# A change to a kernel

A Trainium2 kernel in Tile for eight cores. Each change is traced through the code before it is run; then its result is given, and at the end why.

## The inputs

From the reference program:

~~~python
D_MODEL = 1024
BATCH = 1
SEQ = 512
DEPTH = 1
N_ATTN_HEADS = 8
HEAD_DIM = 64
ATTN_WIDTH = N_ATTN_HEADS * HEAD_DIM
MOBA_BLOCK = 256
MOBA_TOPK = 3
MOBA_Q_BLOCK = 64
N_SGU_GROUPS = 8
SGU_GROUP_DIM = 64
SGU_WIDTH = N_SGU_GROUPS * SGU_GROUP_DIM
SGU_CHUNK = 128
D_FF = 2816
CONV_WIDTH = 3
N_MOD = 6
EPS = 1e-6
IN_WIDTH = 3 * ATTN_WIDTH + 2 * SGU_WIDTH + 2 * D_MODEL
kernel_name = 'hybrid_moba_gmlp_convffn_adaln'
_drawn_inputs = setup_float32
def setup_float32(seed: int = 0) -> dict:
    key = jax.random.key(0)
    ks = jax.random.split(key, 18)
    def nrm(k, shape, scale):
        return jax.random.normal(k, shape, jnp.float32) * scale
    L = DEPTH
    return {
        'x': nrm(ks[0], (BATCH, SEQ, D_MODEL), 1.0),
        'c': nrm(ks[1], (BATCH, D_MODEL), 1.0),
        'w_mod': nrm(ks[2], (L, D_MODEL, N_MOD * D_MODEL), 0.5 * D_MODEL ** -0.5),
        'b_mod': nrm(ks[3], (L, N_MOD * D_MODEL), 0.02),
        'g_mix': 1.0 + nrm(ks[4], (L, D_MODEL), 0.05),
        'w_in': nrm(ks[5], (L, D_MODEL, IN_WIDTH), D_MODEL ** -0.5),
        'g_sgu': 1.0 + nrm(ks[6], (L, SGU_WIDTH), 0.05),
        'w_sgu_s': nrm(ks[7], (L, N_SGU_GROUPS, SGU_CHUNK, SGU_CHUNK), SGU_CHUNK ** -0.5),
        'b_sgu_s': 1.0 + nrm(ks[8], (L, N_SGU_GROUPS, SGU_CHUNK), 0.1),
        'w_attn_br': nrm(ks[9], (L, ATTN_WIDTH, D_MODEL), ATTN_WIDTH ** -0.5),
        'w_sgu_br': nrm(ks[10], (L, SGU_WIDTH, D_MODEL), SGU_WIDTH ** -0.5),
        'w_out': nrm(ks[11], (L, D_MODEL, D_MODEL), D_MODEL ** -0.5),
        'g_ffn': 1.0 + nrm(ks[12], (L, D_MODEL), 0.05),
        'w_up': nrm(ks[13], (L, D_MODEL, 2 * D_FF), D_MODEL ** -0.5),
        'w_conv': nrm(ks[14], (L, CONV_WIDTH, 2 * D_FF), CONV_WIDTH ** -0.5),
        'b_conv': nrm(ks[15], (L, 2 * D_FF), 0.02),
        'w_down': nrm(ks[16], (L, D_FF, D_MODEL), D_FF ** -0.5),
        'g_final': 1.0 + nrm(ks[17], (D_MODEL,), 0.05),
    }
def setup_float32(seed=0):
    import zlib
    import numpy as np
    out = dict(_drawn_inputs(seed))
    spreads = {}
    factors = {'b_mod': 2.904,
     'g_mix': 6.102,
     'g_sgu': 8.0,
     'b_sgu_s': 5.113,
     'g_ffn': 4.069,
     'b_conv': 8.0}
    for name, (base, spread) in spreads.items():
        noise = np.random.default_rng([zlib.crc32(name.encode()), seed]).standard_normal(out[name].shape)
        drawn = base * np.exp(spread * noise) if base else spread * noise
        out[name] = jnp.asarray(drawn.astype(out[name].dtype))
    for name, factor in factors.items():
        out[name] = (out[name] * factor).astype(out[name].dtype)
    return out
def setup_inputs():
    return {k: jnp.asarray(v).astype(jnp.bfloat16) for k, v in setup_float32(0).items()}
~~~

## The kernel

This version passes the check below.

~~~python
import concourse.bass as bass
from concourse.libnrt import PhysicalAddress, get_dma_mask_from_physical, logical_to_physical_core_id
from concourse import mybir
BF = mybir.dt.bfloat16
F32 = mybir.dt.float32
ACT = mybir.ActivationFunctionType
ALU = mybir.AluOpType
AX = mybir.AxisListType
SEQ8 = ("core_a", "core_b", "hbm")
EPS = 1e-6
NEG = -1e30
SYNC = mybir.DependencyInfo(mybir.DependencyClass.Sync, mybir.DependencyReason.DATA)
BLK = [(0, 128), (128, 128), (256, 96)]
def input_shard_spec():
    return {
        "x": (None, SEQ8, None),
        "c": (None, SEQ8),
        "w_mod": (None, SEQ8, None),
        "w_down": (None, SEQ8, None),
        "g_sgu": (None, SEQ8),
        "w_sgu_s": (None, SEQ8, None, None),
        "b_sgu_s": (None, SEQ8, None),
    }
def kernel(tc, ins, outs):
    nc = tc.nc
    V, S, G, T, P = nc.vector, nc.scalar, nc.gpsimd, nc.tensor, nc.sync
    x, c, w_mod, b_mod, g_mix = ins["x"], ins["c"], ins["w_mod"], ins["b_mod"], ins["g_mix"]
    w_in, g_sgu, w_sgu, b_sgu = ins["w_in"], ins["g_sgu"], ins["w_sgu_s"], ins["b_sgu_s"]
    w_ab, w_sb, w_out, g_ffn = ins["w_attn_br"], ins["w_sgu_br"], ins["w_out"], ins["g_ffn"]
    w_up, w_conv, b_conv, w_down, g_fin = ins["w_up"], ins["w_conv"], ins["b_conv"], ins["w_down"], ins["g_final"]
    out = outs[0]
    from contextlib import ExitStack
    es = ExitStack()
    cp = es.enter_context(tc.sbuf_pool(name="cp", bufs=1))
    psp = es.enter_context(tc.psum_pool(name="psp", bufs=8))
    def sb(shape, dt, name):
        return cp.tile(shape, dt, name=name)
    def ps(dt=F32, name="mm"):
        return psp.tile([128, 512 if dt == F32 else 1024], dt, name=name, tag="mm")
    E = mybir.EngineType
    es.enter_context(tc.manual_schedule(engines={E.PE, E.Activation, E.DVE, E.SP, E.Pool}))
    def gate(load, inst):
        tc.add_manual_dep(load.ins, inst.ins.name, SYNC, reason="keep the DMA queues free for the exchange")
        return load
    c_sb = sb([128, 1], BF, "c_sb")
    x_sb = sb([64, 1024], BF, "x_sb")
    wmod = sb([128, 6144], BF, "wmod")
    vec_sb = sb([48, 128], BF, "vec_sb")
    gmx_sb = sb([8, 128], BF, "gmx_sb")
    gff_sb = sb([8, 128], BF, "gff_sb")
    win = sb([128, 8, 576], BF, "win")
    P.dma_start(out=x_sb[:], in_=x[0, :, :])
    S.dma_start(out=c_sb[:], in_=c[0, :].rearrange("(p o) -> p o", o=1))
    S.preload_act_table(ACT.Gelu_apprx_tanh)
    P.dma_start(out=wmod[:, 0:2048], in_=w_mod[0, :, 0:2048])
    S.dma_start(out=vec_sb[:], in_=b_mod[0, :].rearrange("(j p) -> j p", p=128))
    pid = nc.sync.partition_id()
    def load_win(dst, col, n):
        return P.dma_start(out=win[:, :, dst:dst + n],
                           in_=w_in[0, :, bass.ds(pid * n + col, n)].rearrange("(c p) n -> p c n", p=128))
    load_win(0, 0, 64)
    load_win(64, 512, 64)
    P.dma_start(out=gmx_sb[:], in_=g_mix[0, :].rearrange("(j p) -> j p", p=128))
    idf = sb([128, 128], F32, "idf")
    idb = sb([128, 128], BF, "idb")
    ones = sb([128, 128], BF, "ones")
    zer = sb([128, 512], BF, "zer")
    mskN = sb([128, 128], BF, "mskN")
    mskT = sb([128, 128], BF, "mskT")
    mhalf = sb([128, 4], F32, "mhalf")
    epsT = sb([128, 1], F32, "epsT")
    qT = sb([128, 512], BF, "qT"); kT = sb([128, 512], BF, "kT")
    vaug = sb([128, 4, 65], BF, "vaug")
    m16 = sb([128, 16], F32, "m16")
    esel = sb([128, 4, 64], BF, "esel")
    pair = sb([128, 128], F32, "pair")
    G.memset(idf[:], 0.0)
    G.affine_select(out=idf[:], in_=idf[:], compare_op=ALU.not_equal, fill=1.0, base=0, pattern=[[-1, 128]], channel_multiplier=1)
    V.memset(zer[:], 0.0)
    V.memset(ones[:], 1.0)
    V.memset(mhalf[:], -0.5)
    V.memset(epsT[:], EPS)
    V.memset(qT[64:128, :], 0.0)
    V.memset(kT[64:128, :], 0.0)
    V.memset(vaug[:], 1.0)
    V.memset(esel[:], 0.0)
    G.memset(mskN[:], 0.0)
    G.affine_select(out=mskN[:], in_=mskN[:], compare_op=ALU.is_ge, fill=NEG, base=0, pattern=[[-1, 128]], channel_multiplier=1)
    G.memset(mskT[:], 0.0)
    G.affine_select(out=mskT[:], in_=mskT[:], compare_op=ALU.is_ge, fill=NEG, base=0, pattern=[[1, 128]], channel_multiplier=-1)
    def warm(n):
        pwm = ps()
        for _ in range(n):
            T.matmul(pwm[:], lhsT=zer[:, 0:128], rhs=zer[:], start=True, stop=True, skip_group_check=True)
    modA_s = sb([128, 16], F32, "modA_s"); modA_d = sb([128, 8, 16], F32, "modA_d")
    modB_s = sb([128, 24], F32, "modB_s"); modB_d = sb([128, 8, 24], F32, "modB_d")
    modC_s = sb([128, 8], F32, "modC_s"); modC_d = sb([128, 8, 8], F32, "modC_d")
    xn_s = [sb([128, 256], BF, f"xn_s{i}") for i in range(2)]
    xn_d = [sb([128, 8, 256], BF, f"xn_d{i}") for i in range(2)]
    ss_s = sb([128, 4], F32, "ss_s"); ss_d = sb([128, 8, 4], F32, "ss_d")
    gt_s = sb([128, 2, 512], BF, "gt_s"); gt_d = sb([128, 8, 2, 64], BF, "gt_d")
    at_s = sb([128, 512], BF, "at_s"); at_d = sb([128, 8, 64], BF, "at_d")
    h2_s = [sb([128, 256], BF, f"h2_s{i}") for i in range(2)]
    h2_d = [sb([128, 8, 256], BF, f"h2_d{i}") for i in range(2)]
    y_s = [sb([128, 1024], BF, f"y_s{i}") for i in range(4)]
    y_d = [sb([128, 1024], BF, f"y_d{i}") for i in range(4)]
    o_s = sb([128, 512], BF, "o_s"); o_d = sb([128, 8, 512], BF, "o_d")
    cc = es.enter_context(tc.collective(
        replica_groups=[list(range(8))], sems=15,
        shared_outs=[t[:] for t in (modA_d, modB_d, modC_d, *xn_d, ss_d, gt_d, at_d, *h2_d, *y_d, o_d)]))
    nsem = [0]
    def gather(d, s):
        sem = cc.sems[nsem[0]]; nsem[0] += 1
        inc = cc.remote_dma_broadcast_einops(d, s, remote_sem=sem, repeat="R p f -> S p R f")
        cc.wait_inc(sem, inc, acquire=[d])
    def a2a(d, s, pat="R p (S s) -> S p R s"):
        sem = cc.sems[nsem[0]]; nsem[0] += 1
        inc = cc.remote_dma_broadcast_einops(d, s, remote_sem=sem, rearrange=pat)
        cc.wait_inc(sem, inc, acquire=[d])
    warm(5)
    sqx = sb([64, 1024], BF, "sqx"); ssx = sb([64, 2], F32, "ssx"); rsx = sb([64, 1], F32, "rsx")
    tnh = sb([128, 1], F32, "tnh"); chalf = sb([128, 1], F32, "chalf"); cact = sb([128, 1], BF, "cact")
    V.tensor_scalar(chalf[:], c_sb[:], 0.5, None, ALU.mult)
    S.activation(tnh[:], c_sb[:], ACT.Tanh, scale=0.5)
    V.scalar_tensor_tensor(sqx[:, 512:1024], x_sb[:, 512:1024], 1.0, x_sb[:, 512:1024], ALU.mult, ALU.mult, accum_out=ssx[:, 1:2])
    S.activation(sqx[:, 0:512], x_sb[:, 0:512], ACT.Square, accum_out=ssx[:, 0:1])
    V.scalar_tensor_tensor(cact[:], tnh[:], 1.0, chalf[:], ALU.add, ALU.mult)
    ssq = sb([64, 1], F32, "ssq")
    V.tensor_tensor(ssq[:], ssx[:, 0:1], ssx[:, 1:2], ALU.add)
    V.tensor_scalar(ssq[:], ssq[:], 1.0 / 1024, EPS, ALU.mult, ALU.add)
    V.tensor_copy(idb[:], idf[:])
    G.tensor_tensor(rsx[:], ssq[:], mhalf[0:64, 0:1], ALU.pow)
    xn = sb([64, 1024], BF, "xn")
    def mod_mm(j0, n):
        pm = ps()
        for j in range(n):
            T.matmul(pm[:, j:j + 1], lhsT=wmod[:, (j0 + j) * 128:(j0 + j + 1) * 128], rhs=cact[:],
                     start=(j == 0), stop=True, skip_group_check=True)
        return pm
    vec = sb([128, 56], F32, "vec")
    b8 = sb([128, 48], F32, "b8")
    vt = ps(BF)
    T.transpose(vt[:, 0:48], vec_sb[:], idb[0:48, 0:48])
    pmA = mod_mm(0, 16)
    pt = [ps(BF) for _ in range(2)]
    for h in range(2):
        V.tensor_scalar(xn[:, 512 * h:512 * h + 512], x_sb[:, 512 * h:512 * h + 512], rsx[:], None, ALU.mult)
        for k in range(4):
            kk = 4 * h + k
            T.transpose(pt[h][:, k * 64:k * 64 + 64], xn[:, kk * 128:kk * 128 + 128], idb[0:64, 0:64])
    S.activation(vec[:, 0:48], vt[:, 0:48], ACT.Copy)
    V.tensor_copy(xn_s[0][:], pt[0][:, 0:256])
    last_xn = S.activation(xn_s[1][:], pt[1][:, 0:256], ACT.Copy)
    V.tensor_scalar(b8[:], vec[:, 0:48], 0.125, None, ALU.mult)
    V.tensor_tensor(modA_s[:], pmA[:, 0:16], b8[:, 0:16], ALU.add)
    gather(xn_d[0][:], xn_s[0][:])
    gather(modA_d[:], modA_s[:])
    gather(xn_d[1][:], xn_s[1][:])
    mA = sb([128, 16], F32, "mA")
    mB = sb([128, 24], F32, "mB")
    mC = sb([128, 8], F32, "mC")
    wbr = sb([128, 8, 1024], BF, "wbr")
    wo = sb([128, 8, 1024], BF, "wo")
    def load_wbr(i, q):
        p0, w = ((0, w_ab), (64, w_sb))[i]
        return P.dma_start(out=wbr[p0:p0 + 64, :, 512 * q:512 * q + 512],
                           in_=w[0, :, 512 * q:512 * q + 512].rearrange("(r p) n -> p r n", p=64))
    gate(load_win(128, 2048, 64), last_xn)
    load_win(192, 1536, 64)
    load_win(256, 1024, 64)
    load_win(320, 2560, 256)
    wsg = sb([128, 128], BF, "wsg")
    bsg = sb([128, 1], BF, "bsg")
    gsg = sb([128, 64], BF, "gsg")
    P.dma_start(out=wsg[:], in_=w_sgu[0, 0, :, :])
    P.dma_start(out=bsg[:], in_=b_sgu[0, 0, :].rearrange("(p o) -> p o", o=1))
    P.dma_start(out=gsg[:], in_=g_sgu[0:1, :].broadcast_to([128, 64]))
    P.dma_start(out=gff_sb[:], in_=g_ffn[0, :].rearrange("(j p) -> j p", p=128))
    load_wbr(0, 0)
    pt2 = ps(BF)
    for k in range(8):
        T.transpose(pt2[:, k * 64:k * 64 + 64], x_sb[:, k * 128:k * 128 + 128], idb[0:64, 0:64])
    pg1 = ps(BF)
    T.transpose(pg1[:, 0:8], gmx_sb[:], idb[0:8, 0:8])
    V.tensor_copy(vec[:, 48:56], pg1[:, 0:8])
    xT = sb([128, 8, 64], F32, "xT")
    S.activation(xT[:].rearrange("p a b -> p (a b)"), pt2[:, 0:512], ACT.Copy)
    V.tensor_reduce(m16[:], idb[:].rearrange("p (r i) -> p i r", i=16), AX.X, ALU.add)
    V.tensor_tensor(pair[:, 0:64], idf[:, 0:64], idf[:, 64:128], ALU.add)
    V.tensor_copy(pair[:, 64:128], pair[:, 0:64])
    for t in range(4):
        V.tensor_copy(esel[:, t, 16 * t:16 * t + 16], m16[:])
    V.tensor_reduce(mA[:], modA_d[:].rearrange("p r f -> p f r"), AX.X, ALU.add)
    A1 = sb([128, 8], F32, "A1")
    V.scalar_tensor_tensor(A1[:], mA[:, 8:16], 1.0, vec[:, 48:56], ALU.add, ALU.mult)
    hT = sb([128, 8, 512], BF, "hT")
    for k in range(8):
        xnv = xn_d[k // 4][:].rearrange("p r (c s) -> p c r s", c=4)[:, k % 4]
        hk = hT[:, k].rearrange("p (r s) -> p r s", r=8)
        if k in (2, 5, 7):
            S.activation(hk, xnv, ACT.Identity, scale=A1[:, k:k + 1], bias=mA[:, k:k + 1])
        else:
            V.tensor_scalar(hk, xnv, A1[:, k:k + 1], mA[:, k:k + 1], ALU.mult, ALU.add)
    warm(5)
    pq = ps(); pk = ps()
    for i, k in enumerate((0, 1, 2, 3, 4, 6, 5, 7)):
        T.matmul(pq[0:64, :], lhsT=win[:, k, 0:64], rhs=hT[:, k], start=(i == 0), stop=(i == 7))
        T.matmul(pk[64:128, :], lhsT=win[:, k, 64:128], rhs=hT[:, k], start=(i == 0), stop=(i == 7))
    S.activation(qT[0:64, :], pq[0:64, :], ACT.Copy, scale=0.125)
    V.tensor_copy(kT[0:64, :], pk[64:128, :])
    def nat(p, t, w, c0, n, st):
        for k in range(8):
            T.matmul(p[:, w:w + n], lhsT=hT[:, k, t * 128:t * 128 + 128], rhs=win[:, k, c0:c0 + n],
                     start=(k == 0 and st), stop=(k == 7), skip_group_check=True)
    gvu = sb([128, 4, 128], F32, "gvu")
    sqv = sb([128, 4, 64], F32, "sqv")
    negm = sb([128, 4], F32, "negm")
    dg = sb([128, 512], BF, "dg")
    pS = {}
    for i in (3, 2, 1, 0):
        pS[i] = ps()
        n = (i + 1) * 128
        T.matmul(pS[i][:, 0:n], lhsT=qT[:, i * 128:n], rhs=kT[:, 0:n], start=True, stop=False, skip_group_check=True)
        T.matmul(pS[i][:, i * 128:n], lhsT=idb[:], rhs=mskN[:], start=False, stop=True, skip_group_check=True)
    for i in (3, 2, 1, 0):
        V.tensor_reduce(negm[:, i:i + 1], pS[i][:, 0:(i + 1) * 128], AX.X, ALU.max, negate=True)
    pv = [ps() for _ in range(2)]
    for t in range(4):
        nat(pv[t // 2], t, (t % 2) * 128, 128, 128, t % 2 == 0)
    for i in (3, 2):
        S.activation(dg[:, i * 128:i * 128 + 128], idb[:], ACT.Copy, scale=negm[:, i:i + 1])
    S.activation(gvu[:, 0:2], pv[0][:, 0:256].rearrange("p (t n) -> p t n", t=2), ACT.Gelu_apprx_tanh)
    for i in (1, 0):
        S.activation(dg[:, i * 128:i * 128 + 128], idb[:], ACT.Copy, scale=negm[:, i:i + 1])
    S.activation(gvu[:, 2:4], pv[1][:, 0:256].rearrange("p (t n) -> p t n", t=2), ACT.Gelu_apprx_tanh)
    S.preload_act_table(ACT.Exp)
    for t in range(4):
        last_ss = V.scalar_tensor_tensor(sqv[:, t], gvu[:, t, 0:64], 1.0, gvu[:, t, 0:64], ALU.mult, ALU.mult, accum_out=ss_s[:, t:t + 1])
    gather(ss_d[:], ss_s[:])
    PT = sb([128, 4, 512], BF, "PT")
    for kt in (3, 2, 1, 0):
        o = kt * 128
        pT = ps()
        T.matmul(pT[:, o:512], lhsT=kT[:, o:o + 128], rhs=qT[:, o:512], start=True, stop=False, skip_group_check=True)
        T.matmul(pT[:, o:512], lhsT=ones[:], rhs=dg[:, o:512], start=False, stop=False, skip_group_check=True)
        T.matmul(pT[:, o:o + 128], lhsT=idb[:], rhs=mskT[:], start=False, stop=True, skip_group_check=True)
        S.activation(PT[:, kt, o:512], pT[:, o:512], ACT.Exp)
    pvv = ps()
    for t in range(4):
        nat(pvv, t, t * 64, 256, 64, t == 0)
    V.tensor_copy(vaug[:, :, 0:64], pvv[:, 0:256].rearrange("p (t n) -> p t n", t=4))
    wsgT = sb([128, 128], BF, "wsgT")
    gff = sb([128, 8], F32, "gff")
    pw = ps(BF)
    T.transpose(pw[:, 0:128], wsg[:], idb[:])
    T.transpose(pw[:, 128:136], gff_sb[:], idb[0:8, 0:8])
    V.tensor_copy(wsgT[:], pw[:, 0:128])
    V.tensor_copy(gff[:], pw[:, 128:136])
    G.affine_select(out=wsgT[:], in_=wsgT[:], compare_op=ALU.is_ge, fill=0.0, base=0, pattern=[[1, 128]], channel_multiplier=-1)
    pg = [ps() for _ in range(2)]
    def gate_mm(g, ks):
        for k in ks:
            T.matmul(pg[g][:], lhsT=win[:, k, 320 + 128 * g:448 + 128 * g], rhs=hT[:, k], start=(k == 0), stop=(k == 7))
    gate_mm(0, range(8))
    S.activation(gt_s[:, 0], pg[0][:], ACT.Tanh, scale=0.5)
    gate(load_wbr(1, 0), last_ss)
    load_wbr(0, 1)
    comb = sb([128, 4, 128], BF, "comb")
    po = ps()
    for i in range(4):
        for kt in range(i + 1):
            T.matmul(po[:, i * 65:i * 65 + 65], lhsT=PT[:, kt, i * 128:i * 128 + 128], rhs=vaug[:, kt],
                     start=(i == 0 and kt == 0), stop=(kt == i), skip_group_check=True)
    pov = po[:, 0:260].rearrange("p (t n) -> p t n", t=4)
    rec = sb([128, 4, 1], F32, "rec")
    ssr = sb([128, 4], F32, "ssr"); rsv = sb([128, 4], F32, "rsv")
    V.tensor_reduce(ssr[:], ss_d[:].rearrange("p r f -> p f r"), AX.X, ALU.add)
    V.tensor_scalar(ssr[:], ssr[:], 1.0 / 512, EPS, ALU.mult, ALU.add)
    G.tensor_tensor(rsv[:], ssr[:], mhalf[:], ALU.pow)
    vsn = sb([128, 4, 64], BF, "vsn")
    for t in range(4):
        V.scalar_tensor_tensor(vsn[:, t], gvu[:, t, 0:64], rsv[:, t:t + 1], gsg[:], ALU.mult, ALU.mult)
    pmx = ps()
    T.matmul(pmx[:, 0:256], lhsT=wsgT[:], rhs=vsn[:].rearrange("p t n -> p (t n)"), start=True, stop=True)
    V.reciprocal(rec[:], pov[:, :, 64:65])
    last_cmb = V.tensor_tensor(comb[:, :, 0:64], pov[:, :, 0:64], rec[:].broadcast_to([128, 4, 64]), ALU.mult)
    V.scalar_tensor_tensor(comb[:, :, 64:128], pmx[:, 0:256].rearrange("p (t n) -> p t n", t=4), bsg[:], gvu[:, :, 64:128], ALU.add, ALU.mult)
    gate_mm(1, range(4))
    psg = ps(BF)
    for t in range(4):
        T.transpose(psg[:, t * 128:t * 128 + 128], comb[:, t], idb[:])
    V.tensor_scalar(at_s[:], psg[:, 0:512], 0.5, None, ALU.mult)
    a2a(at_d[:], at_s[:])
    gate_mm(1, range(4, 8))
    S.activation(gt_s[:, 1], pg[1][:], ACT.Tanh, scale=0.5)
    S.preload_act_table(ACT.Abs_reciprocal_sqrt)
    a2a(gt_d[:], gt_s[:], "R p g (S s) -> S p R g s")
    gate(load_wbr(1, 1), last_cmb)
    wup = sb([128, 8, 704], BF, "wup")
    wdn = sb([128, 3, 1024], BF, "wdn")
    cv = sb([8, 352], BF, "cv")
    gfb = sb([128, 512], BF, "gfb")
    def load_wo(q):
        P.dma_start(out=wo[:, 2 * q:2 * q + 2], in_=w_out[0, 256 * q:256 * q + 256, :].rearrange("(r p) n -> p r n", p=128))
    def load_wup(kh, h):
        return P.dma_start(out=wup[:, 4 * kh:4 * kh + 4, 352 * h:352 * h + 352],
                           in_=w_up[0, 512 * kh:512 * kh + 512, bass.ds(pid * 352 + 2816 * h, 352)].rearrange("(c p) n -> p c n", p=128))
    load_wo(0)
    load_wo(1)
    P.dma_start(out=wmod[:, 2048:5120], in_=w_mod[0, :, 2048:5120])
    load_wo(2)
    load_wo(3)
    P.dma_start(out=wmod[:, 5120:6144], in_=w_mod[0, :, 5120:6144])
    for h in range(2):
        P.dma_start(out=cv[4 * h:4 * h + 3, :], in_=w_conv[0, :, bass.ds(pid * 352 + 2816 * h, 352)])
        P.dma_start(out=cv[4 * h + 3:4 * h + 4, :], in_=b_conv[0:1, bass.ds(pid * 352 + 2816 * h, 352)])
    for kh in range(2):
        for h in range(2):
            load_wup(kh, h)
    warm(3)
    mT = sb([128, 8, 64], BF, "mT")
    m1 = sb([128, 8, 64], BF, "m1")
    m2 = sb([128, 8, 64], BF, "m2")
    pa = [ps() for _ in range(2)]
    pb = [ps() for _ in range(2)]
    ga = gt_d[:, 0:4].rearrange("p r g s -> p (r g) s")
    gs = gt_d[:, 4:8].rearrange("p r g s -> p (r g) s")
    for h in range(2):
        for cb in range(4):
            col = (4 * h + cb) * 128
            for r in range(8):
                st = (cb == 0 and r == 0)
                T.matmul(pa[h][:, cb * 64:cb * 64 + 64], lhsT=wbr[0:64, r, col:col + 128], rhs=at_d[0:64, r], start=st, stop=(r == 7), skip_group_check=True)
                T.matmul(pb[h][:, cb * 64:cb * 64 + 64], lhsT=wbr[64:128, r, col:col + 128], rhs=at_d[64:128, r], start=st, stop=(r == 7), skip_group_check=True)
        hs = slice(4 * h, 4 * h + 4)
        V.scalar_tensor_tensor(m1[:, hs], ga[:, hs], 1.0, pa[h][:, 0:256].rearrange("p (c s) -> p c s", c=4), ALU.add, ALU.mult)
        V.scalar_tensor_tensor(m2[:, hs], gs[:, hs], 1.0, pb[h][:, 0:256].rearrange("p (c s) -> p c s", c=4), ALU.add, ALU.mult)
        V.tensor_tensor(mT[:, hs], m1[:, hs], m2[:, hs], ALU.add)
    pmB = mod_mm(16, 24)
    V.tensor_tensor(modB_s[:], pmB[:, 0:24], b8[:, 16:40], ALU.add)
    gather(modB_d[:], modB_s[:])
    V.tensor_reduce(mB[:], modB_d[:].rearrange("p r f -> p f r"), AX.X, ALU.add)
    A2 = sb([128, 8], F32, "A2")
    V.scalar_tensor_tensor(A2[:], mB[:, 16:24], 1.0, gff[:], ALU.add, ALU.mult)
    x2 = sb([128, 8, 64], F32, "x2")
    sq2 = sb([128, 8, 64], BF, "sq2")
    x2A = sb([128, 8, 64], F32, "x2A")
    pw2 = [ps() for _ in range(2)]
    for kh in range(2):
        for h in range(2):
            for cb in range(4):
                col = (4 * h + cb) * 128
                for k in range(4 * kh, 4 * kh + 4):
                    T.matmul(pw2[h][:, cb * 64:cb * 64 + 64], lhsT=wo[:, k, col:col + 128], rhs=mT[:, k],
                             start=(cb == 0 and k == 0), stop=(k == 7), skip_group_check=True)
    dgf = sb([128, 1024], F32, "dgf")
    onf = sb([128, 128], F32, "onf")
    gbc = sb([128, 1024], F32, "gbc")
    V.memset(onf[:], 1.0)
    pss = ps()
    for h in range(2):
        hs = slice(4 * h, 4 * h + 4)
        for cb in range(4):
            b = 4 * h + cb
            V.scalar_tensor_tensor(x2[:, b], pw2[h][:, cb * 64:cb * 64 + 64], mB[:, b:b + 1], xT[:, b], ALU.mult, ALU.add)
        S.activation(sq2[:, hs], x2[:, hs], ACT.Square)
        for cb in range(4):
            b = 4 * h + cb
            T.matmul(pss[:, 0:64], lhsT=ones[:], rhs=sq2[:, b], start=(b == 0), stop=(b == 7))
        V.tensor_tensor(x2A[:, hs], x2[:, hs], A2[:, hs].unsqueeze(2).broadcast_to([128, 4, 64]), ALU.mult)
    pmC = mod_mm(40, 8)
    rs2 = sb([128, 64], F32, "rs2")
    S.activation(rs2[:], pss[:, 0:64], ACT.Abs_reciprocal_sqrt, scale=1.0 / 1024, bias=epsT[:])
    S.preload_act_table(ACT.Silu)
    h2t = sb([128, 8, 64], F32, "h2t")
    for h in range(2):
        hs = slice(4 * h, 4 * h + 4)
        V.tensor_tensor(h2t[:, hs], x2A[:, hs], rs2[:].unsqueeze(1).broadcast_to([128, 4, 64]), ALU.mult)
        last_h2 = V.tensor_tensor(h2_s[h][:].rearrange("p (c s) -> p c s", c=4), h2t[:, hs],
                                  mB[:, 8 + 4 * h:12 + 4 * h].unsqueeze(2).broadcast_to([128, 4, 64]), ALU.add)
        gather(h2_d[h][:], h2_s[h][:])
    V.tensor_tensor(modC_s[:], pmC[:, 0:8], b8[:, 40:48], ALU.add)
    gather(modC_d[:], modC_s[:])
    gate(P.dma_start(out=wdn[:, 0:2], in_=w_down[0, 0:256, :].rearrange("(b p) n -> p b n", p=128)), last_h2)
    P.dma_start(out=wdn[0:96, 2], in_=w_down[0, 256:352, :])
    for h in range(2):
        P.dma_start(out=gfb[64 * h:64 * h + 64, :], in_=g_fin[512 * h:512 * h + 512].rearrange("(o n) -> o n", o=1).broadcast_to([64, 512]))
    cvT = sb([128, 3, 8], F32, "cvT")
    pc = ps(BF)
    for b, (o, n) in enumerate(BLK):
        T.transpose(pc[0:n, b * 8:b * 8 + 8], cv[:, o:o + n], idb[0:8, 0:8])
    S.activation(cvT[:, 0:2].rearrange("p b f -> p (b f)"), pc[:, 0:16], ACT.Copy)
    S.activation(cvT[0:96, 2], pc[0:96, 16:24], ACT.Copy)
    pF = ps()
    for cb in range(8):
        hp = 64 * (cb // 4)
        T.matmul(pF[hp:hp + 64, (cb % 4) * 128:(cb % 4) * 128 + 128], lhsT=x2[:, cb], rhs=idf[:],
                 start=(cb % 4 == 0), stop=False, skip_group_check=True)
    V.tensor_reduce(mC[:], modC_d[:].rearrange("p r f -> p f r"), AX.X, ALU.add)
    for cb in range(8):
        V.tensor_scalar(dgf[:, cb * 128:cb * 128 + 128], idf[:], mC[:, cb:cb + 1], None, ALU.mult)
    for h in range(2):
        pgb = ps()
        T.matmul(pgb[:], lhsT=onf[:], rhs=dgf[:, 512 * h:512 * h + 512], start=True, stop=True)
        S.activation(gbc[:, 512 * h:512 * h + 512], pgb[:], ACT.Copy)
    wdg = sb([128, 3, 1024], BF, "wdg")
    for b, (o, n) in enumerate(BLK):
        G.tensor_tensor(wdg[0:n, b], wdn[0:n, b], gbc[0:n], ALU.mult)
    hv = [h2_d[h][:].rearrange("p r (c s) -> p c r s", c=4) for h in range(2)]
    ff = [sb([128, 512], BF, f"ff{b}") for b in range(3)]
    ta = [[sb([128, 512], F32, f"t{b}{g}") for g in range(2)] for b in range(2)]
    sl = [sb([128, 512], F32, f"sl{b}") for b in range(2)]
    def up(pu, b, g, kh):
        o, n = BLK[b]
        for k in range(4 * kh, 4 * kh + 4):
            T.matmul(pu[0:n], lhsT=wup[:, k, 352 * g + o:352 * g + o + n], rhs=hv[kh][:, k % 4], start=(k == 0), stop=(k == 7))
    def conv(pu, b, g):
        o, n = BLK[b]
        tt = ta[b % 2][g]
        w = lambda i: cvT[0:n, b, 4 * g + i:4 * g + i + 1]
        S.activation(tt[0:n], pu[0:n], ACT.Identity, scale=w(2), bias=w(3))
        V.scalar_tensor_tensor(tt[0:n, 1:], pu[0:n, 0:511], w(1), tt[0:n, 1:], ALU.mult, ALU.add)
        V.scalar_tensor_tensor(tt[0:n, 2:], pu[0:n, 0:510], w(0), tt[0:n, 2:], ALU.mult, ALU.add)
    def glu(b):
        n = BLK[b][1]
        S.activation(sl[b % 2][0:n], ta[b % 2][0][0:n], ACT.Silu)
        rows = lambda a: a.rearrange("p (r t i) -> p r t i", t=4, i=16)
        V.tensor_tensor(ff[b][0:n].rearrange("p (t r i) -> p r t i", t=4, i=16), rows(sl[b % 2][0:n]), rows(ta[b % 2][1][0:n]), ALU.mult)
    pus = [ps() for _ in range(2)]
    for g in range(2):
        up(pus[g], 0, g, 0)
    for b in range(3):
        for g in range(2):
            if b:
                pus[g] = ps()
                up(pus[g], b, g, 0)
            up(pus[g], b, g, 1)
            conv(pus[g], b, g)
        glu(b)
    S.preload_act_table(ACT.Abs_reciprocal_sqrt)
    def down(py, t, h, bs):
        for b in bs:
            n = BLK[b][1]
            T.matmul(py[:], lhsT=ff[b][0:n, 128 * t:128 * t + 128],
                     rhs=wdg[0:n, b, 512 * h:512 * h + 512], start=(b == 0), stop=(b == 2))
    order = [(t, h) for t in range(4) for h in range(2)]
    pys = {}
    for t, h in order[0:5]:
        pys[t, h] = ps()
        down(pys[t, h], t, h, (0, 1))
    for t, h in order:
        if (t, h) not in pys:
            pys[t, h] = ps()
            down(pys[t, h], t, h, (0, 1))
        down(pys[t, h], t, h, (2,))
        dst = y_s[t][:, 512 * h:512 * h + 512]
        if h:
            V.tensor_copy(dst, pys[t, h][:])
        else:
            S.activation(dst, pys[t, h][:], ACT.Copy)
        if h:
            a2a(y_d[t][:], y_s[t][:], "R (S i) f -> S (R i) f")
    for t in range(4):
        for h in range(2):
            T.matmul(pF[64 * h:64 * h + 64, :], lhsT=esel[:, t], rhs=y_d[t][:, 512 * h:512 * h + 512],
                     start=False, stop=(t == 3), skip_group_check=True)
    sq3 = sb([128, 512], BF, "sq3")
    ss3 = sb([128, 1], F32, "ss3"); rs3 = sb([128, 1], F32, "rs3")
    S.activation(sq3[:], pF[:], ACT.Square, accum_out=ss3[:])
    pz = ps()
    T.matmul(pz[:, 0:1], lhsT=pair[:], rhs=ss3[:], start=True, stop=True)
    S.activation(rs3[:], pz[:, 0:1], ACT.Abs_reciprocal_sqrt, scale=1.0 / 1024, bias=epsT[:])
    V.scalar_tensor_tensor(o_s[:], pF[:], rs3[:], gfb[:], ALU.mult, ALU.mult)
    gather(o_d[:], o_s[:])
    ov = out[0].rearrange("(r s) (h d) -> h s r d", r=8, h=2)
    P.dma_start(out=ov[0], in_=o_d[0:64])
    S.dma_start(out=ov[1], in_=o_d[64:128])
    es.close()
~~~

## The check

Each version is built for the chip and then run in the instruction-level simulator with its race detector on. The run must end, and the outputs must be finite and agree with the reference within bounds. A version can fail by a data race, a semaphore race, a deadlock, NaN or inf, wrong values, a read of memory that it has not written, or a refusal by the build. The simulator fills memory that was never written with NaN and refuses most reads of bytes that still belong to an earlier tile. Tile gives a tile its slot at its first write; tiles of one tag take their slots in the order in which the code first writes them, while other ready work may be reordered; a deadlock over slots is found when the kernel is built. The race detector takes semaphore waits and drains, with what follows from them, as order. Queue order serves between TensorE's matmuls and transposes, except in the row-tile case below; on another engine it does not order a compute instruction's write after an earlier compute instruction's read, whatever the distance. It also counts as data races, when nothing orders them, two engines on one PSUM bank and 32-partition quadrant, reads included; two matmuls from different row tiles of one tiling mode into one bank and quadrant; and two Pool instructions in which different Q7 cores both read or both write the same 16 partitions, the cores being counted from each operand's start partition. A wait on an engine's compute instruction covers its earlier compute instructions. Most reads of SBUF or PSUM bytes last written under another tensor's name are refused, padding included.

## Change 1, to the kernel above

~~~diff
--- before.py
+++ after.py
@@ -93,21 +93,21 @@
         for _ in range(n):
             T.matmul(pwm[:], lhsT=zer[:, 0:128], rhs=zer[:], start=True, stop=True, skip_group_check=True)
     modA_s = sb([128, 16], F32, "modA_s"); modA_d = sb([128, 8, 16], F32, "modA_d")
-    modB_s = sb([128, 24], F32, "modB_s"); modB_d = sb([128, 8, 24], F32, "modB_d")
-    modC_s = sb([128, 8], F32, "modC_s"); modC_d = sb([128, 8, 8], F32, "modC_d")
+    modB_s = sb([128, 32], F32, "modB_s"); modB_d = sb([128, 8, 32], F32, "modB_d")
     xn_s = [sb([128, 256], BF, f"xn_s{i}") for i in range(2)]
     xn_d = [sb([128, 8, 256], BF, f"xn_d{i}") for i in range(2)]
     ss_s = sb([128, 4], F32, "ss_s"); ss_d = sb([128, 8, 4], F32, "ss_d")
     gt_s = sb([128, 2, 512], BF, "gt_s"); gt_d = sb([128, 8, 2, 64], BF, "gt_d")
     at_s = sb([128, 512], BF, "at_s"); at_d = sb([128, 8, 64], BF, "at_d")
-    h2_s = [sb([128, 256], BF, f"h2_s{i}") for i in range(2)]
-    h2_d = [sb([128, 8, 256], BF, f"h2_d{i}") for i in range(2)]
+    h2_s = [sb([128, 128], BF, f"h2_s{i}") for i in range(4)]
+    h2_d = [sb([128, 8, 128], BF, f"h2_d{i}") for i in range(4)]
     y_s = [sb([128, 1024], BF, f"y_s{i}") for i in range(4)]
     y_d = [sb([128, 1024], BF, f"y_d{i}") for i in range(4)]
-    o_s = sb([128, 512], BF, "o_s"); o_d = sb([128, 8, 512], BF, "o_d")
+    o_s = [sb([128, 256], BF, f"o_s{i}") for i in range(2)]
+    o_d = [sb([128, 8, 256], BF, f"o_d{i}") for i in range(2)]
     cc = es.enter_context(tc.collective(
-        replica_groups=[list(range(8))], sems=15,
-        shared_outs=[t[:] for t in (modA_d, modB_d, modC_d, *xn_d, ss_d, gt_d, at_d, *h2_d, *y_d, o_d)]))
+        replica_groups=[list(range(8))], sems=17,
+        shared_outs=[t[:] for t in (modA_d, modB_d, *xn_d, ss_d, gt_d, at_d, *h2_d, *y_d, *o_d)]))
     nsem = [0]
     def gather(d, s):
         sem = cc.sems[nsem[0]]; nsem[0] += 1
@@ -117,7 +117,6 @@
         sem = cc.sems[nsem[0]]; nsem[0] += 1
         inc = cc.remote_dma_broadcast_einops(d, s, remote_sem=sem, rearrange=pat)
         cc.wait_inc(sem, inc, acquire=[d])
-    warm(5)
     sqx = sb([64, 1024], BF, "sqx"); ssx = sb([64, 2], F32, "ssx"); rsx = sb([64, 1], F32, "rsx")
     tnh = sb([128, 1], F32, "tnh"); chalf = sb([128, 1], F32, "chalf"); cact = sb([128, 1], BF, "cact")
     V.tensor_scalar(chalf[:], c_sb[:], 0.5, None, ALU.mult)
@@ -157,8 +156,7 @@
     gather(modA_d[:], modA_s[:])
     gather(xn_d[1][:], xn_s[1][:])
     mA = sb([128, 16], F32, "mA")
-    mB = sb([128, 24], F32, "mB")
-    mC = sb([128, 8], F32, "mC")
+    mB = sb([128, 32], F32, "mB")
     wbr = sb([128, 8, 1024], BF, "wbr")
     wo = sb([128, 8, 1024], BF, "wo")
     def load_wbr(i, q):
@@ -176,7 +174,7 @@
     P.dma_start(out=bsg[:], in_=b_sgu[0, 0, :].rearrange("(p o) -> p o", o=1))
     P.dma_start(out=gsg[:], in_=g_sgu[0:1, :].broadcast_to([128, 64]))
     P.dma_start(out=gff_sb[:], in_=g_ffn[0, :].rearrange("(j p) -> j p", p=128))
-    load_wbr(0, 0)
+    P.dma_start(out=wmod[:, 2048:5120], in_=w_mod[0, :, 2048:5120])
     pt2 = ps(BF)
     for k in range(8):
         T.transpose(pt2[:, k * 64:k * 64 + 64], x_sb[:, k * 128:k * 128 + 128], idb[0:64, 0:64])
@@ -201,7 +199,7 @@
             S.activation(hk, xnv, ACT.Identity, scale=A1[:, k:k + 1], bias=mA[:, k:k + 1])
         else:
             V.tensor_scalar(hk, xnv, A1[:, k:k + 1], mA[:, k:k + 1], ALU.mult, ALU.add)
-    warm(5)
+    warm(8)
     pq = ps(); pk = ps()
     for i, k in enumerate((0, 1, 2, 3, 4, 6, 5, 7)):
         T.matmul(pq[0:64, :], lhsT=win[:, k, 0:64], rhs=hT[:, k], start=(i == 0), stop=(i == 7))
@@ -263,7 +261,9 @@
             T.matmul(pg[g][:], lhsT=win[:, k, 320 + 128 * g:448 + 128 * g], rhs=hT[:, k], start=(k == 0), stop=(k == 7))
     gate_mm(0, range(8))
     S.activation(gt_s[:, 0], pg[0][:], ACT.Tanh, scale=0.5)
-    gate(load_wbr(1, 0), last_ss)
+    gate(P.dma_start(out=wmod[:, 5120:6144], in_=w_mod[0, :, 5120:6144]), last_ss)
+    load_wbr(0, 0)
+    load_wbr(1, 0)
     load_wbr(0, 1)
     comb = sb([128, 4, 128], BF, "comb")
     po = ps()
@@ -285,39 +285,43 @@
     V.reciprocal(rec[:], pov[:, :, 64:65])
     last_cmb = V.tensor_tensor(comb[:, :, 0:64], pov[:, :, 0:64], rec[:].broadcast_to([128, 4, 64]), ALU.mult)
     V.scalar_tensor_tensor(comb[:, :, 64:128], pmx[:, 0:256].rearrange("p (t n) -> p t n", t=4), bsg[:], gvu[:, :, 64:128], ALU.add, ALU.mult)
-    gate_mm(1, range(4))
     psg = ps(BF)
     for t in range(4):
         T.transpose(psg[:, t * 128:t * 128 + 128], comb[:, t], idb[:])
-    V.tensor_scalar(at_s[:], psg[:, 0:512], 0.5, None, ALU.mult)
+    last_at = V.tensor_scalar(at_s[:], psg[:, 0:512], 0.5, None, ALU.mult)
     a2a(at_d[:], at_s[:])
-    gate_mm(1, range(4, 8))
-    S.activation(gt_s[:, 1], pg[1][:], ACT.Tanh, scale=0.5)
+    pmB = mod_mm(16, 32)
+    gate_mm(1, range(8))
+    last_gt = S.activation(gt_s[:, 1], pg[1][:], ACT.Tanh, scale=0.5)
+    V.tensor_tensor(modB_s[:], pmB[:, 0:32], b8[:, 16:48], ALU.add)
+    gather(modB_d[:], modB_s[:])
     S.preload_act_table(ACT.Abs_reciprocal_sqrt)
     a2a(gt_d[:], gt_s[:], "R p g (S s) -> S p R g s")
-    gate(load_wbr(1, 1), last_cmb)
+    gate(load_wbr(1, 1), last_at)
     wup = sb([128, 8, 704], BF, "wup")
     wdn = sb([128, 3, 1024], BF, "wdn")
     cv = sb([8, 352], BF, "cv")
     gfb = sb([128, 512], BF, "gfb")
     def load_wo(q):
-        P.dma_start(out=wo[:, 2 * q:2 * q + 2], in_=w_out[0, 256 * q:256 * q + 256, :].rearrange("(r p) n -> p r n", p=128))
+        return P.dma_start(out=wo[:, 2 * q:2 * q + 2], in_=w_out[0, 256 * q:256 * q + 256, :].rearrange("(r p) n -> p r n", p=128))
     def load_wup(kh, h):
         return P.dma_start(out=wup[:, 4 * kh:4 * kh + 4, 352 * h:352 * h + 352],
                            in_=w_up[0, 512 * kh:512 * kh + 512, bass.ds(pid * 352 + 2816 * h, 352)].rearrange("(c p) n -> p c n", p=128))
-    load_wo(0)
-    load_wo(1)
-    P.dma_start(out=wmod[:, 2048:5120], in_=w_mod[0, :, 2048:5120])
-    load_wo(2)
-    load_wo(3)
-    P.dma_start(out=wmod[:, 5120:6144], in_=w_mod[0, :, 5120:6144])
+    gate(load_wo(0), last_gt)
+    for q in range(1, 4):
+        load_wo(q)
     for h in range(2):
         P.dma_start(out=cv[4 * h:4 * h + 3, :], in_=w_conv[0, :, bass.ds(pid * 352 + 2816 * h, 352)])
         P.dma_start(out=cv[4 * h + 3:4 * h + 4, :], in_=b_conv[0:1, bass.ds(pid * 352 + 2816 * h, 352)])
     for kh in range(2):
         for h in range(2):
             load_wup(kh, h)
-    warm(3)
+    V.tensor_reduce(mB[:], modB_d[:].rearrange("p r f -> p f r"), AX.X, ALU.add)
+    A2 = sb([128, 8], F32, "A2")
+    V.scalar_tensor_tensor(A2[:], mB[:, 16:24], 1.0, gff[:], ALU.add, ALU.mult)
+    dgf = sb([128, 1024], BF, "dgf")
+    for cb in range(8):
+        V.tensor_scalar(dgf[:, cb * 128:cb * 128 + 128], idb[:], mB[:, 24 + cb:25 + cb], None, ALU.mult)
     mT = sb([128, 8, 64], BF, "mT")
     m1 = sb([128, 8, 64], BF, "m1")
     m2 = sb([128, 8, 64], BF, "m2")
@@ -336,13 +340,8 @@
         V.scalar_tensor_tensor(m1[:, hs], ga[:, hs], 1.0, pa[h][:, 0:256].rearrange("p (c s) -> p c s", c=4), ALU.add, ALU.mult)
         V.scalar_tensor_tensor(m2[:, hs], gs[:, hs], 1.0, pb[h][:, 0:256].rearrange("p (c s) -> p c s", c=4), ALU.add, ALU.mult)
         V.tensor_tensor(mT[:, hs], m1[:, hs], m2[:, hs], ALU.add)
-    pmB = mod_mm(16, 24)
-    V.tensor_tensor(modB_s[:], pmB[:, 0:24], b8[:, 16:40], ALU.add)
-    gather(modB_d[:], modB_s[:])
-    V.tensor_reduce(mB[:], modB_d[:].rearrange("p r f -> p f r"), AX.X, ALU.add)
-    A2 = sb([128, 8], F32, "A2")
-    V.scalar_tensor_tensor(A2[:], mB[:, 16:24], 1.0, gff[:], ALU.add, ALU.mult)
     x2 = sb([128, 8, 64], F32, "x2")
+    xg = sb([128, 8, 64], F32, "xg")
     sq2 = sb([128, 8, 64], BF, "sq2")
     x2A = sb([128, 8, 64], F32, "x2A")
     pw2 = [ps() for _ in range(2)]
@@ -353,67 +352,54 @@
                 for k in range(4 * kh, 4 * kh + 4):
                     T.matmul(pw2[h][:, cb * 64:cb * 64 + 64], lhsT=wo[:, k, col:col + 128], rhs=mT[:, k],
                              start=(cb == 0 and k == 0), stop=(k == 7), skip_group_check=True)
-    dgf = sb([128, 1024], F32, "dgf")
-    onf = sb([128, 128], F32, "onf")
-    gbc = sb([128, 1024], F32, "gbc")
-    V.memset(onf[:], 1.0)
+    gbc = sb([128, 1024], BF, "gbc")
+    pgb = [ps() for _ in range(2)]
+    for h in range(2):
+        T.matmul(pgb[h][:], lhsT=ones[:], rhs=dgf[:, 512 * h:512 * h + 512], start=True, stop=True)
+    cvT = sb([128, 3, 8], F32, "cvT")
+    pc = ps(BF)
+    for b, (o, n) in enumerate(BLK):
+        T.transpose(pc[0:n, b * 8:b * 8 + 8], cv[:, o:o + n], idb[0:8, 0:8])
+    S.activation(gbc[:, 0:512], pgb[0][:], ACT.Copy)
     pss = ps()
     for h in range(2):
         hs = slice(4 * h, 4 * h + 4)
-        for cb in range(4):
-            b = 4 * h + cb
-            V.scalar_tensor_tensor(x2[:, b], pw2[h][:, cb * 64:cb * 64 + 64], mB[:, b:b + 1], xT[:, b], ALU.mult, ALU.add)
+        V.tensor_tensor(xg[:, hs], pw2[h][:, 0:256].rearrange("p (c s) -> p c s", c=4),
+                        mB[:, hs].unsqueeze(2).broadcast_to([128, 4, 64]), ALU.mult)
+        V.tensor_tensor(x2[:, hs], xg[:, hs], xT[:, hs], ALU.add)
         S.activation(sq2[:, hs], x2[:, hs], ACT.Square)
         for cb in range(4):
             b = 4 * h + cb
             T.matmul(pss[:, 0:64], lhsT=ones[:], rhs=sq2[:, b], start=(b == 0), stop=(b == 7))
         V.tensor_tensor(x2A[:, hs], x2[:, hs], A2[:, hs].unsqueeze(2).broadcast_to([128, 4, 64]), ALU.mult)
-    pmC = mod_mm(40, 8)
     rs2 = sb([128, 64], F32, "rs2")
     S.activation(rs2[:], pss[:, 0:64], ACT.Abs_reciprocal_sqrt, scale=1.0 / 1024, bias=epsT[:])
     S.preload_act_table(ACT.Silu)
     h2t = sb([128, 8, 64], F32, "h2t")
-    for h in range(2):
-        hs = slice(4 * h, 4 * h + 4)
-        V.tensor_tensor(h2t[:, hs], x2A[:, hs], rs2[:].unsqueeze(1).broadcast_to([128, 4, 64]), ALU.mult)
-        last_h2 = V.tensor_tensor(h2_s[h][:].rearrange("p (c s) -> p c s", c=4), h2t[:, hs],
-                                  mB[:, 8 + 4 * h:12 + 4 * h].unsqueeze(2).broadcast_to([128, 4, 64]), ALU.add)
-        gather(h2_d[h][:], h2_s[h][:])
-    V.tensor_tensor(modC_s[:], pmC[:, 0:8], b8[:, 40:48], ALU.add)
-    gather(modC_d[:], modC_s[:])
+    for qd in range(4):
+        hs = slice(2 * qd, 2 * qd + 2)
+        V.tensor_tensor(h2t[:, hs], x2A[:, hs], rs2[:].unsqueeze(1).broadcast_to([128, 2, 64]), ALU.mult)
+        last_h2 = V.tensor_tensor(h2_s[qd][:].rearrange("p (c s) -> p c s", c=2), h2t[:, hs],
+                                  mB[:, 8 + 2 * qd:10 + 2 * qd].unsqueeze(2).broadcast_to([128, 2, 64]), ALU.add)
+        gather(h2_d[qd][:], h2_s[qd][:])
     gate(P.dma_start(out=wdn[:, 0:2], in_=w_down[0, 0:256, :].rearrange("(b p) n -> p b n", p=128)), last_h2)
     P.dma_start(out=wdn[0:96, 2], in_=w_down[0, 256:352, :])
     for h in range(2):
         P.dma_start(out=gfb[64 * h:64 * h + 64, :], in_=g_fin[512 * h:512 * h + 512].rearrange("(o n) -> o n", o=1).broadcast_to([64, 512]))
-    cvT = sb([128, 3, 8], F32, "cvT")
-    pc = ps(BF)
-    for b, (o, n) in enumerate(BLK):
-        T.transpose(pc[0:n, b * 8:b * 8 + 8], cv[:, o:o + n], idb[0:8, 0:8])
     S.activation(cvT[:, 0:2].rearrange("p b f -> p (b f)"), pc[:, 0:16], ACT.Copy)
     S.activation(cvT[0:96, 2], pc[0:96, 16:24], ACT.Copy)
-    pF = ps()
-    for cb in range(8):
-        hp = 64 * (cb // 4)
-        T.matmul(pF[hp:hp + 64, (cb % 4) * 128:(cb % 4) * 128 + 128], lhsT=x2[:, cb], rhs=idf[:],
-                 start=(cb % 4 == 0), stop=False, skip_group_check=True)
-    V.tensor_reduce(mC[:], modC_d[:].rearrange("p r f -> p f r"), AX.X, ALU.add)
-    for cb in range(8):
-        V.tensor_scalar(dgf[:, cb * 128:cb * 128 + 128], idf[:], mC[:, cb:cb + 1], None, ALU.mult)
-    for h in range(2):
-        pgb = ps()
-        T.matmul(pgb[:], lhsT=onf[:], rhs=dgf[:, 512 * h:512 * h + 512], start=True, stop=True)
-        S.activation(gbc[:, 512 * h:512 * h + 512], pgb[:], ACT.Copy)
+    S.activation(gbc[:, 512:1024], pgb[1][:], ACT.Copy)
     wdg = sb([128, 3, 1024], BF, "wdg")
     for b, (o, n) in enumerate(BLK):
         G.tensor_tensor(wdg[0:n, b], wdn[0:n, b], gbc[0:n], ALU.mult)
-    hv = [h2_d[h][:].rearrange("p r (c s) -> p c r s", c=4) for h in range(2)]
+    hv = [h2_d[h][:].rearrange("p r (c s) -> p c r s", c=2) for h in range(4)]
     ff = [sb([128, 512], BF, f"ff{b}") for b in range(3)]
     ta = [[sb([128, 512], F32, f"t{b}{g}") for g in range(2)] for b in range(2)]
     sl = [sb([128, 512], F32, f"sl{b}") for b in range(2)]
-    def up(pu, b, g, kh):
+    def up(pu, b, g, ks):
         o, n = BLK[b]
-        for k in range(4 * kh, 4 * kh + 4):
-            T.matmul(pu[0:n], lhsT=wup[:, k, 352 * g + o:352 * g + o + n], rhs=hv[kh][:, k % 4], start=(k == 0), stop=(k == 7))
+        for k in ks:
+            T.matmul(pu[0:n], lhsT=wup[:, k, 352 * g + o:352 * g + o + n], rhs=hv[k // 2][:, k % 2], start=(k == 0), stop=(k == 7))
     def conv(pu, b, g):
         o, n = BLK[b]
         tt = ta[b % 2][g]
@@ -426,15 +412,15 @@
         S.activation(sl[b % 2][0:n], ta[b % 2][0][0:n], ACT.Silu)
         rows = lambda a: a.rearrange("p (r t i) -> p r t i", t=4, i=16)
         V.tensor_tensor(ff[b][0:n].rearrange("p (t r i) -> p r t i", t=4, i=16), rows(sl[b % 2][0:n]), rows(ta[b % 2][1][0:n]), ALU.mult)
-    pus = [ps() for _ in range(2)]
-    for g in range(2):
-        up(pus[g], 0, g, 0)
     for b in range(3):
+        pus = [ps() for _ in range(2)]
+        if b == 0:
+            for qd in range(4):
+                for g in range(2):
+                    up(pus[g], b, g, (2 * qd, 2 * qd + 1))
         for g in range(2):
             if b:
-                pus[g] = ps()
-                up(pus[g], b, g, 0)
-            up(pus[g], b, g, 1)
+                up(pus[g], b, g, range(8))
             conv(pus[g], b, g)
         glu(b)
     S.preload_act_table(ACT.Abs_reciprocal_sqrt)
@@ -445,7 +431,7 @@
                      rhs=wdg[0:n, b, 512 * h:512 * h + 512], start=(b == 0), stop=(b == 2))
     order = [(t, h) for t in range(4) for h in range(2)]
     pys = {}
-    for t, h in order[0:5]:
+    for t, h in order[0:6]:
         pys[t, h] = ps()
         down(pys[t, h], t, h, (0, 1))
     for t, h in order:
@@ -460,19 +446,46 @@
             S.activation(dst, pys[t, h][:], ACT.Copy)
         if h:
             a2a(y_d[t][:], y_s[t][:], "R (S i) f -> S (R i) f")
-    for t in range(4):
-        for h in range(2):
-            T.matmul(pF[64 * h:64 * h + 64, :], lhsT=esel[:, t], rhs=y_d[t][:, 512 * h:512 * h + 512],
-                     start=False, stop=(t == 3), skip_group_check=True)
+    pF = [ps() for _ in range(2)]
+    for cb in range(8):
+        hp = 64 * (cb // 4)
+        T.matmul(pF[(cb % 4) // 2][hp:hp + 64, (cb % 2) * 128:(cb % 2) * 128 + 128], lhsT=x2[:, cb], rhs=idf[:],
+                 start=(cb % 2 == 0), stop=False, skip_group_check=True)
+    for t in range(4):
+        for j in range(2):
+            for h in range(2):
+                c0 = 512 * h + 256 * j
+                T.matmul(pF[j][64 * h:64 * h + 64, 0:256], lhsT=esel[:, t], rhs=y_d[t][:, c0:c0 + 256],
+                         start=False, stop=(t == 3), skip_group_check=True)
     sq3 = sb([128, 512], BF, "sq3")
-    ss3 = sb([128, 1], F32, "ss3"); rs3 = sb([128, 1], F32, "rs3")
-    S.activation(sq3[:], pF[:], ACT.Square, accum_out=ss3[:])
+    ss3 = [sb([128, 1], F32, f"ss3{j}") for j in range(2)]; rs3 = sb([128, 1], F32, "rs3")
+    x3 = sb([128, 256], F32, "x3")
+    S.activation(sq3[:, 0:256], pF[0][:, 0:256], ACT.Square, accum_out=ss3[0][:])
+    V.tensor_copy(x3[:], pF[1][:, 0:256])
+    V.scalar_tensor_tensor(sq3[:, 256:512], x3[:], 1.0, x3[:], ALU.mult, ALU.mult, accum_out=ss3[1][:])
     pz = ps()
-    T.matmul(pz[:, 0:1], lhsT=pair[:], rhs=ss3[:], start=True, stop=True)
+    for j in range(2):
+        T.matmul(pz[:, 0:1], lhsT=pair[:], rhs=ss3[j][:], start=(j == 0), stop=(j == 1))
     S.activation(rs3[:], pz[:, 0:1], ACT.Abs_reciprocal_sqrt, scale=1.0 / 1024, bias=epsT[:])
-    V.scalar_tensor_tensor(o_s[:], pF[:], rs3[:], gfb[:], ALU.mult, ALU.mult)
-    gather(o_d[:], o_s[:])
-    ov = out[0].rearrange("(r s) (h d) -> h s r d", r=8, h=2)
-    P.dma_start(out=ov[0], in_=o_d[0:64])
-    S.dma_start(out=ov[1], in_=o_d[64:128])
+    V.scalar_tensor_tensor(o_s[0][:], pF[0][:, 0:256], rs3[:], gfb[:, 0:256], ALU.mult, ALU.mult)
+    V.scalar_tensor_tensor(o_s[1][:], x3[:], rs3[:], gfb[:, 256:512], ALU.mult, ALU.mult)
+    def route(arm, a, b):
+        base = arm.logical - arm.logical % 8
+        src, dst = (logical_to_physical_core_id(base + q, arm.node_id_4) for q in (a, b))
+        mask = get_dma_mask_from_physical(src, dst)
+        return PhysicalAddress.from_phys(dst, node_id=arm.node_id_4), mask, bin(mask).count("1")
+    osem = cc.sems[nsem[0]:nsem[0] + 2]
+    for arm in tc.SwitchCoreId([E.Pool], n=128):
+        r = arm.logical % 8
+        to, mask, _ = route(arm, r, 0)
+        for j in range(2):
+            cc.remote_dma(o_d[j][:, r], o_s[j][:], remote_sem=osem[j], pid=to.pnc, routing_id=to.rid, dma_engine_mask=mask)
+        if r == 0:
+            total = sum(route(arm, q, 0)[2] for q in range(8))
+            for j in range(2):
+                cc.wait_inc(osem[j], total, acquire=[o_d[j][:]])
+    ov = out[0].rearrange("(r s) (h j d) -> h j s r d", r=8, h=2, j=2)
+    for j in range(2):
+        P.dma_start(out=ov[0, j], in_=o_d[j][0:64])
+        S.dma_start(out=ov[1, j], in_=o_d[j][64:128])
     es.close()
~~~

### Trace

1. Hunks in order.
- Buffers: `modB_s/d` grow to 32 columns and `modC_*` go. `h2_s/d` become four of 128 columns, `o_s/o_d` two of 256; `sems=17`.
- First `warm(5)` removed, second becomes `warm(8)` (tag mm).
- `mB` has 32 columns, `mC` gone.
- `wmod[:, 2048:5120]` loads early; `wmod[:, 5120:6144]` is gated on `last_ss`, followed by three `load_wbr`.
- `pmB = mod_mm(16, 32)` and the modB gather move between the at and gt exchanges; `gate_mm(1, ...)` is one run after them; new gates on `last_at`, `last_gt`.
- `dgf`, `gbc` become BF; `pgb`, `pc` move ahead of `pss`; `xg` is added.
- h2 goes out in quarters; `up` takes `ks`; six early `pys`.
- `pF` becomes two late banks; `x3`, `ss3` pair.
- The last gather becomes `remote_dma` to logical core 0 in `tc.SwitchCoreId`; the output DMAs are split by j.

2. Semaphore count. Takers of `nsem`: xn0, modA, xn1 (3), ss (4), at (5), modB (6), gt (7), h2 ×4 (11), y ×4 (15). `osem = cc.sems[15:17]`, so 17 is exact. No semaphore is shared with another exchange.

3. modB columns. `mod_mm(16, 32)` reads `wmod` columns 16·128 = 2048 to 48·128 = 6144; the two loads cover 2048:5120 and 5120:6144. `b8[:, 16:48]` has 32 columns, from a 48-wide `b8`. The old mC was chunks 40..47, now `mB[:, 24:32]`, and `24 + cb` ends at 31. `mB[:, 8+2qd:10+2qd]` ends at 14:16. Indices agree.

4. Can the gates close a cycle? The SP queue holds the early wmod load, then the load waiting for `last_ss`, which needs `gvu` from `win` columns 128:256, loaded earlier on SP. Next is `load_wbr(1,1)` waiting for `last_at`, which needs ss_d, wsg, bsg, gsg and V columns, all loaded earlier. `load_wo(0)` waits for `last_gt`; its PE work follows `pmB`, whose wmod loads are already ahead on SP. `cv` follows wo, and the moved `pc` transposes need only that. Every edge points backward.

5. Exchange order. Every core sends at, then modB, then gt, so even if each wait blocks its queue the peers have made the same send. modB needs `pmB` and `b8`, neither fed by at_d or gt_d. The reduction into `mB` precedes m1 on VectorE, and modB does not depend on m1. No cycle.

6. PSUM slots, by first write: vt 0, pmA 1, pt 2-3, pt2 4, gmx transpose 5, warm 6, pq 7, pk 8, pS 9-12, pv 13-14, pT 15-18, pvv 19, pw 20, pg[0] 21, po 22, pmx 23, psg 24, pmB 25, pg[1] 26, pa/pb 27-30, pw2 31-32, pgb 33-34, pc 35, pss 36, pus 37-42, pys 43-50, pF 51-52, pz 53. Even under strict rotation over eight, pus 41-42 need pgb released, which ACT does before the first conv. The six early pys 43-48 need tiles 35-40, the last pair being block 1's pus, read by conv(1). pys 49-50 need block 2's pus, whose readers precede `glu(2)`. pF 51 needs pys 43 copied. No release needs a later matmul, so six early tiles plus two pus are exactly eight and progress.

7. Is a bank shared by two engines at once? ACT reads `pgb[0]` while PE writes other tiles; each PSUM tile is padded to a bank. At the tail ACT squares `pF[0]` while VectorE copies `pF[1]`: different banks. Later VectorE reads `pF[0]` after `rs3`, which follows ACT's square through ss3 and pz. Closed by the split itself for the square and the copy, and by that chain for the later read.

8. pF flags. cb 0 writes `pF[0][0:64, 0:128]` with start, cb 1 columns 128:256 without; cb 2,3 go to `pF[1]`; cb 4..7 repeat on partitions 64:128. A start clears a whole bank over the written quadrants, as the Trainium skill's PSUM page states. Each bank and half therefore gets one start, before any partial sum there. The odd cb finds clear bits and overwrites. The four y_d passes then add with `start=False` over columns 0:256. K is 128 throughout, so only column tiles differ.

9. h2 quarters. `h2_d` quarter viewed `p r (c s) -> p c r s` with c=2 gives `[128, 8, 64]`, 512 columns; k=0 uses quarter 0 slot 0, k=5 quarter 2 slot 1, k=7 quarter 3 slot 1. Block 0 issues k pairs per qd for both g, start at k=0, stop at k=7, in separate banks. `range(8)` serves later blocks.

10. Precision and operands. `dgf` is idb times a gate rounded to bf16; the ones matmul copies one nonzero per column, so `gbc` is that bf16 gate. Its product `wdg` was bf16 before; an added rounding near 2^-9 touches only the FFN branch. `xg` has one PSUM input and a broadcast SBUF input. `x3` is copied out first, so its square has no pair of PSUM inputs. GpSimd sees only SBUF in `wdg`.

11. Reads of moved names. `gff` is filled before `A2`; `cv` partitions 0:3, 3, 4:7, 7 cover all eight rows. `cvT[0:96, 2]` reads `pc[0:96]`, all written. `sq3` halves are written by different engines and never read. `pair` times both `ss3` tiles accumulates in `pz` with one start: the sum of both column halves.

12. Output shapes. `(h j d)` with h=2, j=2 gives d=256; `ov[h, j]` is `[64, 8, 256]` and `o_d[j][0:64]` matches. `gfb[:, 0:256]` and `[:, 256:512]` match c0 = 512h + 256j.

13. The routed transfer. Core r sends `o_s[j]` to `o_d[j][:, r]` of core 0, r from 0 to 7. Core 0 waits `total`, the sum over q of the popcounts of the same masks the senders use, per semaphore. Slots are disjoint, and increments on osem[0] and osem[1] are separate. The wait acquires `o_d[j]`, so core 0's output DMAs are ordered after all eight arrivals. How `remote_dma` maps a mask to increments is not printed; the Trainium skill counts participating engines for a completion in general, which fits the popcount.

14. What do cores 1..7 read? `P.dma_start(out=ov[0, j], in_=o_d[j][0:64])` stands outside the switch and runs everywhere, while only core 0 receives bytes. On the others `o_d` is never filled, so their own `out` copies would hold the fill. In the earlier code every core held the full result, and `input_shard_spec` names no output sharding. Whether the check takes the result from one core or all is not printed, nor whether a plain DMA copy of unfilled bytes is refused. The destination, the wait at `r == 0` and the ungated store all fit a result taken from core 0. This stays open, and is the one real danger.

15. Weighing. Semaphores, slots, banks, gates, indices and shapes close. The riskiest new access is the `o_d[j]` read. On core 0 it is closed by `cc.wait_inc(osem[j], total, acquire=[o_d[j][:]])`. On the other cores it is harmless only if their output copies are not judged; otherwise unfilled memory is read. The forecast leans to a pass, with that read as the leading alternative.

Verdict before the run: it passes the check (chance of passing: 66 in 100).

### Result

The version read memory that it had not written, or went out of bounds.

~~~text
concourse.bass_interp.WorkerFailure: Worker process crashed during simulation: 2 (exit code 1), 3 (exit code 1), 4 (exit code 1), 5 (exit code 1), 7 (exit code 1), 8 (exit code 1)
Worker 2 raised RuntimeError: Attempt to read data for sbuf tensor o_d0_185 (id: 59) accessed memory that's uninitialized
(The other workers' errors are in this exception's `raised`, and on stderr.)
~~~

## Trying a fix

Step 14 found it: `o_d0_185` is `o_d[0]`, filled only on core 0 but read by the unconditional `P.dma_start(out=ov[0, j], ...)`. The one-destination `cc.remote_dma` is at fault; each core storing `out` needs all eight slices, which a `gather` per half supplies.

~~~diff
--- before.py
+++ after.py
@@ -470,19 +470,6 @@
     V.scalar_tensor_tensor(o_s[0][:], pF[0][:, 0:256], rs3[:], gfb[:, 0:256], ALU.mult, ALU.mult)
     V.scalar_tensor_tensor(o_s[1][:], x3[:], rs3[:], gfb[:, 256:512], ALU.mult, ALU.mult)
-    def route(arm, a, b):
-        base = arm.logical - arm.logical % 8
-        src, dst = (logical_to_physical_core_id(base + q, arm.node_id_4) for q in (a, b))
-        mask = get_dma_mask_from_physical(src, dst)
-        return PhysicalAddress.from_phys(dst, node_id=arm.node_id_4), mask, bin(mask).count("1")
-    osem = cc.sems[nsem[0]:nsem[0] + 2]
-    for arm in tc.SwitchCoreId([E.Pool], n=128):
-        r = arm.logical % 8
-        to, mask, _ = route(arm, r, 0)
-        for j in range(2):
-            cc.remote_dma(o_d[j][:, r], o_s[j][:], remote_sem=osem[j], pid=to.pnc, routing_id=to.rid, dma_engine_mask=mask)
-        if r == 0:
-            total = sum(route(arm, q, 0)[2] for q in range(8))
-            for j in range(2):
-                cc.wait_inc(osem[j], total, acquire=[o_d[j][:]])
+    for j in range(2):
+        gather(o_d[j][:], o_s[j][:])
     ov = out[0].rearrange("(r s) (h j d) -> h j s r d", r=8, h=2, j=2)
     for j in range(2):
~~~

Each core now receives eight slices of `[128, 256]` into both `o_d[j]` and its stores wait for them. The two gathers take `cc.sems[15]` and `cc.sems[16]`, so `sems=17` is exact, and both buffers stand in `shared_outs`. No space is added and the two column halves stay. What remains is a value or race fault in an earlier hunk that the crash hid; banks and indices close in the trace, so a pass is likely. Chance of passing: 88 in 100.

The patched version passed the check.

The run confirms that filling both `o_d[j]` on every core ends the refused read; the patched version was not run on a chip. The patch cures the fault and gives up the send to core 0 alone; the halves stay. "each core storing `out` needs all eight slices" is more than the run shows: each stored byte must be written, but whether the copies of cores 1 to 7 are judged stays open. If they are not, the stores could instead run on core 0 alone.

## Why change 1 failed

The deciding rule is in the stated check: a read of memory that the version has not written fails it, and a DMA's read is not exempt, whatever becomes of the output. Before the change, `gather(o_d[:], o_s[:])` filled `o_d` on every core, so the stores could stand outside any test of the core.

On a chip, the unrepaired code would let seven cores store leftover SBUF bytes into their own `out` while core 0 waits for its arrivals; if only core 0's copy is taken, that does no harm (not run).

The trace in hindsight. Step 14 reached the fault and then left it open: "nor whether a plain DMA copy of unfilled bytes is refused". That was printed: the check lists "a read of memory that it has not written" as a failure, without exempting DMA. Step 15 made the same mistake, calling the read harmless if those copies "are not judged".

Step 5 allows for each wait blocking its queue; `cc.wait_inc` by default executes nothing and holds later reads and writes of the acquired buffers. Its conclusion stands. Step 1 misplaces `gate_mm(1, ...)`: it follows `pmB` but comes before the modB gather, not after it; nothing in the verdict rests on this.

To carry over. When an all-core gather is replaced by a send to one core, check that every remaining read of the destination reads only bytes written on each core that runs it; an unused result does not excuse the read under this check.
